# A change to a kernel

A Trainium2 kernel in raw Bass. Each change is traced through the code before it is run; then its result is given, and at the end why.

## The inputs

From the reference program:

~~~python
D_MODEL = 1024
BATCH = 1
SEQ = 256
DEPTH = 2
DA_HEADS = 4
DA_HEAD_DIM = 64
DA_QK_WIDTH = DA_HEADS * 2 * DA_HEAD_DIM
DA_WIDTH = DA_HEADS * 2 * DA_HEAD_DIM
MLA_HEADS = 8
MLA_Q_RANK = 256
MLA_KV_RANK = 128
MLA_NOPE = 64
MLA_ROPE = 32
MLA_V = 64
MLA_QK = MLA_NOPE + MLA_ROPE
MLA_WIDTH = MLA_HEADS * MLA_V
SSM_D_INNER = D_MODEL
SSM_HEAD_DIM = 64
SSM_HEADS = SSM_D_INNER // SSM_HEAD_DIM
SSM_GROUPS = 4
SSM_STATE = 128
SSM_CONV = 4
SSM_CHUNK = 128
SSM_CONV_DIM = SSM_D_INNER + 2 * SSM_GROUPS * SSM_STATE
FFN_DIM = 2816
FFN_CONV = 3
REL_BUCKETS = 32
REL_MAX_DIST = 128
ROPE_THETA = 10000.0
Q_BLOCK = 128
EPS = 1e-6
_IN_SIZES = (DA_QK_WIDTH, DA_QK_WIDTH, DA_WIDTH, MLA_Q_RANK, MLA_KV_RANK, MLA_ROPE,
             SSM_D_INNER, SSM_CONV_DIM, SSM_HEADS, 3 * D_MODEL)
IN_COLS = sum(_IN_SIZES)
_IN_OFFSETS = tuple(int(v) for v in np.cumsum(_IN_SIZES)[:-1])
f32 = jnp.float32
MEM_LEN = 256
HEAD_DIM = 64
N_CONV_GROUPS = 6
CONV_WIDTH = 31
N_Q_HEADS = 6
def setup_inputs(seed=0):
    out = dict(first_inputs(seed))
    for name, value in second_inputs(seed + 1).items():
        if name != "x":
            out[name + "_2"] = value
    return out
def setup_inputs(seed=0):
    import zlib
    import numpy as np
    out = dict(_drawn_inputs(seed))
    spreads = {}
    factors = {'norm_mix': 3.55,
     'norm_ffn': 2.746,
     'da_q_norm': 8.0,
     'da_k_norm': 8.0,
     'da_subln': 7.075,
     'mla_q_a_norm': 8.0,
     'mla_kv_a_norm': 8.0,
     'mla_q_norm': 8.0,
     'mla_k_norm': 8.0,
     'ssm_conv_b': 4.984,
     'ssm_d': 3.295,
     'ssm_norm': 5.755,
     'ffn_conv_b': 3.103,
     'ffn1_norm_2': 5.519,
     'mix_norm_2': 4.972,
     'conv_b_2': 3.063,
     'conv_ln_g_2': 5.706,
     'conv_ln_b_2': 6.28,
     'swa_q_norm_2': 8.0,
     'swa_k_norm_2': 8.0,
     'swa_sinks_2': 36.6,
     'mem_norm_2': 8.0,
     'mem_q_norm_2': 8.0,
     'mem_k_norm_2': 8.0,
     'ffn2_norm_2': 6.052}
    for name, (base, spread) in spreads.items():
        noise = np.random.default_rng([zlib.crc32(name.encode()), seed]).standard_normal(out[name].shape)
        drawn = base * np.exp(spread * noise) if base else spread * noise
        out[name] = __import__('jax').numpy.asarray(drawn.astype(out[name].dtype))
    for name, factor in factors.items():
        out[name] = (out[name] * factor).astype(out[name].dtype)
    return out
~~~

## The kernel

This version passes the check below. Parts that the changes do not touch are left out, as marked.

~~~python
from contextlib import ExitStack
import numpy as np
import concourse.bass as bass
from concourse import mybir
F32 = mybir.dt.float32
I32 = mybir.dt.int32
F32R = mybir.dt.float32r
ALU = mybir.AluOpType
ACT = mybir.ActivationFunctionType
AX = mybir.AxisListType.X
P = 128
T = 256
NC = T // P
D = 1024
KD = D // P
# ... lines 16 to 20 left out
RING = 3
TURN = RING if RING % 2 == 0 else 2 * RING
UNIT = KD * P
SLOT = 3 * UNIT
TPS = 24
# ... lines 26 to 28 left out
    steps = [("scores", "", 0), ("scores", "", 1)]
# ... lines 30 to 44 left out
    after = [[] for _ in projs]
    last = {key: projs.index(("proj", *of)) for key, of in norms}
    for key, _ in norms:
        after[last[key]] += [("sq", *key)]
        after[last[key] + 1] += [("sum", *key), ("rs", *key)]
    for key, rope in ropes:
# ... lines 51 to 61 left out
XBC_EARLY = 2
# ... lines 63 to 65 left out
MLA = [s for n in range(4) for s in proj("uq", 2 * n, 2 * n + 1) + Z[2 * n]
# ... lines 67 to 74 left out
def steps1a(layer):
    early = proj("cq", 0, 1) + proj("ckv", 0) + proj("krdt", 0) + proj("qk", *range(8)) + proj("va", 0, 1)
    steps = spread(early + MLA + proj("xbc", *range(XBC_EARLY)),
# ... lines 78 to 96 left out
    if layer == 0:
        made = [("bias", "", b) for b in range(1, BUCKETS)]
# ... lines 99 to 112 left out
BUCKETS = 32
BIAS_EARLY = 4
GATES = deal(proj("gate", *range(8, 24)), GATES_AT)
BRANCH_A = [[("branch", "brA", k) for k in range(4 * n, 4 * n + 4)] for n in range(2)]
STEPS1B = ([("silu", "", 0)] + GATES[0] + [("dt", "", 0)]
# ... lines 118 to 120 left out
           + [s for j in range(8) for s in ([("decay", "", j + 1)] if j < 7 else [])
              + ([("sum", "ssm", j // 2 - 1), ("rs", "ssm", j // 2 - 1)] if j % 2 == 0 and j else [])
              + GATES[11 + j] + (BRANCH_A[j - 6] if j > 5 else [])
              + [("y", "", j)] + ([("gates", "", 0)] if j == 5 else [])
              + ([("sq", "ssm", j // 2)] if j % 2 else [])]
# ... lines 126 to 131 stand in the diff
    return [("conv", "", n)]
def after_each(steps, more):
    out, n = [], 0
    for s in steps:
# ... lines 136 to 152 left out
def ranges(blocks, first_tile):
    at, t = {}, first_tile
    for kind, j, n in blocks:
        at[kind, j] = (t, t + n)
        t += n
    return at, t
def used_marks(blocks, tiles, first_tile, end):
    marks, before = {}, first_tile
    real = [b for b in blocks if b[0] != ""]
    for kind, j, n in real:
        t1 = tiles[kind, j][1] if (kind, j, n) != real[-1] else end
        marks[kind, j] = (t1, t1 - before)
        before = t1
# ... lines 166 to 168 left out
def numbered(steps, *wanted):
    return {s: i for i, s in enumerate(s for s in steps if s[0] in wanted)}
# ... lines 171 to 177 stand in the diff
        self.slots = -(-self.end // TPS)
        self.used = used_marks(self.mix, self.tiles, 0, self.slots * TPS)
        self.a_slots = max(self.tiles[kind, j][1] for step, kind, j in self.a if step in ("proj", "ada")) // TPS + RING
        self.nseq = {s[1:]: i for s, i in numbered(order, "sq").items()}
# ... lines 182 to 186 left out
PLANS = [Plan1(l) for l in range(LAYERS)]
# ... lines 188 to 194 left out
def columns(*fields):
    at, n = {}, 0
    for name, width in fields:
        at[name] = n
# ... lines 199 to 205 left out
                      ("ln_b", 3), ("qn", 1), ("kn", 1), ("sinks", 6), ("mem_norm", 8), ("mqn", 1),
                      ("mkn", 1), ("ffn2_norm", 8), ("final_norm", 8))
# ... lines 208 to 220 stand in the diff
        x = sb("x", [P, KD, T])
        h = sb("h", [P, KD, T])
        ones = sb("ones", [P, P])
        eps = sb("eps", [P, 1])
# ... lines 225 to 228 left out
        def sb1(name, shape):
            return first_block.enter_context(nc.sbuf_tensor(name, shape, F32))
        cos1, sin1, bias = sb1("cos1", [P, T]), sb1("sin1", [P, T]), sb1("bias", [P, 4, 384])
# ... lines 232 to 248 stand in the diff
            if len(shape) == 2:
                return v.rearrange("p (a b) -> p a b", a=shape[0])
            return v.rearrange("p (a b c) -> p a b c", a=shape[0], b=shape[1])
        sems = {}
        scope, chain, scope_name = [ctx], {}, {"n": 0, "now": ""}
        def S(name):
            if name not in sems:
                sems[name] = scope[-1].enter_context(nc.semaphore(name + scope_name["now"]))
            return sems[name]
        full = [S(f"slot_full{i}") for i in range(RING)]
# ... lines 259 to 282 left out
        class Engine:
            def __init__(self, eng, name):
                self.e, self.sem, self.name = eng, S(name + "_chain"), name
            def link(self, ins):
                chain[self.name] = chain.get(self.name, 0) + 1
                ins.then_inc(self.sem, 1)
                self.e.wait_ge(self.sem, chain[self.name])
        sum_bank = bank[6]
        def next_squares(act, tag, done):
            for j in range(KD):
                if done is not None:
                    act.wait_ge(*done(j))
                act.activation(h[:, j, :], x[:, j, :], ACT.Square).then_inc(S(tag + "_next_squares"), 1)
            act.wait_ge(S(tag + "_next_squares"), KD)
        def next_sum(pe, tag, j):
            pe.wait_ge(S(tag + "_next_squares"), j + 1)
            pe.matmul(sum_bank[:, 0:T], ones[:, :], h[:, j, :], start=j == 0,
                      stop=j == KD - 1).then_inc(S(tag + "_next_sum"), 1)
        def fetch(sp, g):
            sp.dma_start(ring[:, g % RING, :], A["w"][g]).then_inc(full[g % RING], 16)
        def stream_loop(sp, first, last, sem, value, step, also=None):
            rounds = (last - first) // RING
            with sp.Fori(0, rounds) as i:
                for u in range(RING):
                    sp.wait_ge(sem, i * (RING * step) + (value + u * step))
                    if also is not None:
                        sp.wait_ge(also, i * (RING * step) + (value + u * step))
                    sp.dma_start(ring[:, (first + u) % RING, :], A["w"][bass.ds(i * RING + (first + u), 1)]
                                 ).then_inc(full[(first + u) % RING], 16)
            for g in range(first + rounds * RING, last):
                sp.wait_ge(sem, value + (g - first) * step)
                if also is not None:
                    sp.wait_ge(also, value + (g - first) * step)
# ... lines 316 to 321 stand in the diff
                    seen.add(g)
                    pe.wait_ge(full[g % RING], 16 * (g // RING + 1))
        def norm_pe(pe, tag, ps, hbuf=h):
# ... lines 325 to 329 left out
        def norm_act(act, a, tag, ps, src, hbuf=h, rs=rs_x):
            for j in range(0, KD, 2):
                act.activation(hbuf[:, j:j + 2, :], src[:, j:j + 2, :], ACT.Square).then_inc(S(tag + "_squares"), 1)
# ... lines 333 to 337 left out
        def refine(dve, v, ps, rs, spare, width, read, count):
            dve.scalar_tensor_tensor(spare, ps, width * EPS, rs, ALU.add, ALU.mult).then_inc(read, 1)
# ... lines 340 to 342 left out
        def norm_dve(dve, v, tag, ps, src, weight, dst, last, hbuf=h, rs=rs_x):
# ... lines 344 to 353 left out
        def ffn_pe(pe, tag, conv, final):
            def narrow_pass(j, half, w_, part, start, stop, waits=()):
                for k in range(KD):
                    for name in waits:
                        pe.wait_ge(S(tag + name), k + 1)
                    c0 = half * UNIT + k * P
# ... lines 360 to 362 left out
            def wide_high(j, half, waits=()):
                for k in range(KD):
                    for name in waits:
                        pe.wait_ge(S(tag + name), k + 1)
                    c0 = half * UNIT + k * P
# ... lines 368 to 533 left out
        def ffn(tag, base, conv, weight, shift, finish, more, load=None, final=None):
# ... lines 535 to 647 left out
        def mixer1(layer):
            plan, base = PLANS[layer], BASE1[layer]
            NSEQ, RSEQ, TSEQ, ASEQ, TILES1, USED1 = plan.nseq, plan.rseq, plan.tseq, plan.aseq, plan.tiles, plan.used
# ... lines 651 to 661 stand in the diff
            vaf, vbf = cut(4 * T, (4, T)), cut(4 * T, (4, T))
            rows = cut(1024, (2, 512))
# ... lines 664 to 668 left out
            used["at"] = keep
            qk, vat, vbt = cut(8 * T, (8, T)), cut(4 * T, (2, 512)), cut(4 * T, (2, 512))
            cq, ckv = cut(2 * T, (2, T)), cut(T)
            qb, kb = cut(8 * T, (8, T)), cut(8 * T, (8, T))
# ... lines 673 to 679 stand in the diff
            NORM = {("cq", 0): (slice(0, P), ones[:, :], cq[:, 0:2, :], 256, "qan"),
                    ("ckv", 0): (slice(0, P), ones[:, :], ckv, 128, "kvan")}
            for n in range(2):
                NORM["q", n] = (slice(0, P), C("ones64", P), qk[:, 2 * n:2 * n + 2, :], 64, "qn")
# ... lines 684 to 689 left out
            def flat(ap):
                return ap.rearrange("p a t -> p (a t)") if len(ap.shape) == 3 else ap
            def norm_sq_act(act, key):
                n = NSEQ[key]
                parts, _, src, _, _ = NORM[key]
                if n >= 2:
                    act.wait_ge(S("norm_done"), n - 1)
                w_ = flat(src).shape[-1]
                act.activation(sqb[parts, n % 2, 0:w_], flat(src), ACT.Square).then_inc(S("squares"), 1)
            def norm_sum_pe(pe, key):
                n = NSEQ[key]
                parts, matrix, src, _, name = NORM[key]
                w_ = flat(src).shape[-1]
                row_norm_pe(pe, n, parts, matrix, sqb[parts, n % 2, 0:w_], name in ("qan", "ssm_norm"))
            def norm_rs_act(act, a, key):
                n = NSEQ[key]
                parts, _, src, width, name = NORM[key]
                w_ = T if name in ("qan", "ssm_norm") else flat(src).shape[-1]
# ... lines 708 to 714 left out
            def norm_apply_dve(dve, v, key):
                n = NSEQ[key]
                parts, _, src, width, name = NORM[key]
                dve.wait_ge(S("rs_ready"), n + 1)
                w_ = T if name in ("qan", "ssm_norm") else flat(src).shape[-1]
# ... lines 720 to 727 left out
                else:
                    f = flat(src)
# ... lines 730 to 736 stand in the diff
            def first_half():
                with nc.Block() as block:
                    @block.sync
                    def _(sp):
# ... lines 741 to 756 left out
                        stream_loop(sp, base + RING, base + plan.a_slots, S("tiles_used"), TPS, TPS)
                    @block.tensor
                    def _(pe):
# ... lines 760 to 764 left out
                    def _(act):
# ... lines 766 to 773 left out
                    def _(pool):
# ... lines 775 to 782 left out
                    def _(dve):
# ... lines 784 to 857 left out
            def ada_pe(pe, pair, k):
# ... lines 859 to 861 left out
                t0, t1 = TILES1[pair, k]
                need(pe, seen, base, t0, t1)
                for r in range(4):
                    t = t0 + 4 * r
                    assert t // TPS == (t + 3) // TPS
                    c0 = t % TPS * P
                    m = pe.matmul(bank[3 + i % 2][32 * r:32 * r + 32, :], cact[:, k, :],
                                  ring[:, (base + t // TPS) % RING, c0:c0 + 4 * P], start=k == 0, stop=k == KD - 1,
                                  skip_group_check=True)
                m.then_inc(S("tiles_used"), USED1[pair, k][1])
            def ada_of(pair):
# ... lines 873 to 878 stand in the diff
                        if (kind, j) == ("m0", 6):
                            for k in range(KD):
                                next_sum(pe, "s", k)
                        ada_pe(pe, kind, j)
                    elif step == "adat":
# ... lines 884 to 887 left out
                        if i >= 1:
                            pe.wait_ge(S("tp_free"), i)
# ... lines 890 to 893 left out
                    elif step in ("proj", "branch"):
                        t0, t1 = TILES1[kind, j]
# ... lines 896 to 899 left out
                        else:
# ... lines 901 to 903 left out
                                pe.wait_ge(S("pj_free"), len(pj_index))
                            else:
# ... lines 906 to 911 stand in the diff
                        if kind in ("uq", "uk"):
                            m_rows = 96
                        if kind == "uq":
                            if j == 0:
                                norm_ready(pe, ("cq", 0))
                            src = [cq[:, k, :] for k in range(2)]
                        elif kind in ("uk", "uv"):
                            if (kind, j) == ("uk", 0):
# ... lines 920 to 950 stand in the diff
                        i = RSEQ[kind, j]
                        norm_ready(pe, ("m" + kind, j))
# ... lines 953 to 957 left out
                    elif step == "vt":
                        i = TSEQ[step, kind, j]
                        pe.wait_ge(S("pj_free"), 1 + (pj_index["va", 3] if kind == "va" else pj_index["uv", 3]))
                        if i >= 1:
                            pe.wait_ge(S("tp_free"), i)
# ... lines 963 to 1016 left out
                    elif step == "xt":
                        i = TSEQ[step, kind, j]
                        pe.wait_ge(S("tp_free"), i)
                        c, first = (j // 2, 4 * (j % 2)) if j < 4 else (0, 8)
# ... lines 1021 to 1048 left out
                    elif step == "y":
# ... lines 1050 to 1056 left out
                        for hh in range(2):
                            r = 2 * j + hh
                            out_rows, cols = slice(64 * hh, 64 * hh + 64), slice(64 * r, 64 * r + 64)
                            M = seg[:, j % 2, hh, :]
                            pe.matmul(ov[out_rows, 0:P], xt[:, 0, cols], M[:, 0:P], start=True, stop=True,
                                      skip_group_check=True)
                            pe.matmul(ov[out_rows, P:T], xt[:, 1, cols], M[:, P:T], start=True, stop=False,
                                      skip_group_check=True)
# ... lines 1065 to 1070 stand in the diff
                        trig_act(act)
                        act.wait_ge(S("x_in"), 16)
                        next_squares(act, "s", None)
                    elif step == "start":
                        start_act(act, a)
                    elif step == "adat":
                        i = ASEQ[kind]
                        act.wait_ge(S("tiles_used"), USED1[kind, KD - 1][0])
                        if i >= 2:
                            act.wait_ge(S("tp_ready"), TSEQ[[s for s in TSEQ if s[0] == "adat"][i - 2]] + 1)
                        act.activation(rows[:, i % 2, :], bank[3 + i % 2][:, :], ACT.Copy).then_inc(S("ada_kept"), 1)
                    elif step == "proj":
                        i = pj_index[kind, j]
                        act.wait_ge(S("tiles_used"), USED1[kind, j][0])
# ... lines 1085 to 1091 left out
                        act.activation(dst[0:m_rows, :], bank[i % 2][0:m_rows, 0:T], ACT.Copy).then_inc(S("pj_free"), 1)
                    elif step == "sq":
                        blocks = {"q": [("qk", 2 * j + 1)], "k": [("qk", 2 * j + 5)], "cq": [("cq", 1)],
# ... lines 1095 to 1104 left out
                    elif step == "vt":
                        i = TSEQ[step, kind, j]
                        act.wait_ge(S("tp_ready"), i + 1)
                        act.activation((vat if kind == "va" else vbt)[:, j, :], bank[5][:, :],
                                       ACT.Copy).then_inc(S("tp_free"), 1)
# ... lines 1110 to 1115 left out
                    elif step == "turn" and head_of(j) is not None:
                        n = head_of(j)
                        act.wait_ge(S("tp_ready"), TSEQ[step, kind, j] + 1)
                        if n >= 2:
                            act.wait_ge(S("pv_done"), n - 1)
                        act.activation(pt[:, n % 2, 0:384], bank[5][:, 0:384], ACT.Copy).then_inc(S("tp_free"), 1)
                    elif step == "values" and head_of(j) is not None:
                        n = head_of(j)
                        if n < 4 or n % 2:
                            o = n if n < 4 else 4 + (n - 4) // 2
# ... lines 1126 to 1131 stand in the diff
                            act.activation(v_, v_, ACT.Silu).then_inc(S("xc_silu"), 1)
                        for n in range(4):
                            v_ = flat(z[:, 2 * n:2 * n + 2, :])
                            act.activation(v_, v_, ACT.Silu).then_inc(S("z_silu"), 1)
                        act.preload_act_table_set("natural_log_exp_and_others")
                    elif step == "gates":
                        for n in range(8) if j == 0 else range(8, 12):
# ... lines 1139 to 1146 stand in the diff
                        a.link(act.activation(dtt[HR, :], dtt[HR, :], ACT.Exp, scale=-1.0))
                        act.activation(dtt[HR, :], dtt[HR, :], ACT.Ln, bias=ones[HR, 0:1]).then_inc(S("dt_ln"), 1)
                        act.wait_ge(S("cs_ready"), 1)
                        act.activation(wend[HR, 0:P], cs[HR, 0:P], ACT.Exp, scale=-1.0,
                                       bias=cs[HR, P - 1:P]).then_inc(S("w_exp"), 1)
                    elif step == "dt" or step == "xt":
# ... lines 1153 to 1160 left out
                        ins.then_inc(S("tp_free"), 1)
                    elif step == "cb":
                        act.wait_ge(S("st_ready"), j + 1)
                        act.activation(prev[:, j, :], bank[6][:, 0:T], ACT.Copy).then_inc(S("st_free"), 1)
# ... lines 1165 to 1173 left out
            def steps_dve(dve, v, steps):
                for step, kind, j in steps:
# ... lines 1176 to 1181 left out
                    elif step == "adat":
                        at, pair = ada_of(kind)
# ... lines 1184 to 1186 left out
                        m_ = mods[:, at, 16 * pair:16 * pair + 16]
# ... lines 1188 to 1192 left out
                        if pair != 1:
                            nw, c0 = (("norm_mix", 8), None, ("norm_ffn", 0))[pair]
# ... lines 1195 to 1240 left out
                    elif step == "prob":
# ... lines 1242 to 1251 left out
                        else:
                            v.link(dve.tensor_scalar(rc[:, 1, :], rc[:, 1, :], lamc[:, 4:5], None, ALU.mult))
                            for c, cols in enumerate((slice(0, 128), slice(128, 384))):
# ... lines 1255 to 1260 stand in the diff
                        v.link(dve.tensor_scalar(dt[HR, :], cs[HR, :], 0.0, None, ALU.max))
                        dve.scalar_tensor_tensor(dtt[HR, :], cs[HR, :], -1.0, cs[HR, :], ALU.mult,
# ... lines 1263 to 1272 left out
                        dve.tensor_tensor(wend[HR, 0:P], wend[HR, 0:P], dt[HR, 0:P], ALU.mult).then_inc(S("w_ready"), 1)
# ... lines 1274 to 1308 left out
                    elif step == "branch":
                        n = br_index[kind, j]
                        i = n + len(pj_index)
                        ps = bank[i % 2][:, 0:T]
                        dve.wait_ge(S("tiles_used"), USED1[kind, j][0])
                        if kind == "out":
                            dve.scalar_tensor_tensor(x[:, j, :], ps, mod[:, 16 + j:17 + j], x[:, j, :], ALU.mult,
                                                     ALU.add).then_inc(S("br_free"), 1)
                            continue
                        dve.wait_ge(S("gate_sig"), (8 * ("brA", "brB", "brC").index(kind) + j) // 2 + 1)
                        if kind == "brA":
                            dve.tensor_tensor(merged[:, j, :], gates[:, j, :], ps, ALU.mult).then_inc(S("br_free"), 1)
                        else:
                            i = j + (8 if kind == "brC" else 0)
                            if i >= 2:
                                dve.wait_ge(S("merged"), i - 1)
                            dve.tensor_tensor(tmp[:, i % 2, :], gates[:, (8 if kind == "brB" else 16) + j, :], ps,
# ... lines 1326 to 1336 stand in the diff
                @block.sync
                def _(sp):
                    stream_loop(sp, base + plan.a_slots, base + plan.slots + RING, S("tiles_used"),
# ... lines 1340 to 1363 stand in the diff
                        if step == "branch" and kind in ("brB", "brC"):
                            n = br_index[kind, j]
                            i = j + (8 if kind == "brC" else 0)
                            pool.wait_ge(S("br_free"), n + 1)
                            if i >= 8:
                                pool.wait_ge(S("merged"), i - 7)
                            pool.tensor_tensor(merged[:, j, :], merged[:, j, :], tmp[:, i % 2, :],
# ... lines 1371 to 1377 stand in the diff
            memh, rs_m = cut(8 * T, (8, T)), cut(T)
            mk, mvf, mvt = cut(2 * T, (2, T)), cut(2 * T, (2, T)), cut(2 * T, (2, T))
# ... lines 1380 to 1382 left out
            ropet = cut(512)
# ... lines 1384 to 1393 left out
            NORM = {"mk": (mk, ["mkn", "mkn"]), "qa": (qk[:, 0:2, :], ["qn", "qn"]),
# ... lines 1395 to 1399 left out
            base, seen = BASE2[layer], set()
            def flat(ap):
                return ap.rearrange("p a t -> p (a t)") if len(ap.shape) == 3 else ap
# ... lines 1403 to 1414 left out
            with nc.Block() as block:
                @block.sync
                def _(sp):
                    stream_loop(sp, base + NJ + RING, base + NJ + MIX2_SLOTS + RING, S("tiles_used"), TPS, TPS)
                @block.tensor
                def _(pe):
                    norm_pe(pe, "mm", bank[2], memh)
                    for step, kind, j in STEPS2:
                        if step == "proj":
                            i = pj[kind, j]
                            t0, t1 = TILES2[kind, j]
# ... lines 1426 to 1439 left out
                            m.then_inc(S("tiles_used"), USED2[kind, j][1])
# ... lines 1441 to 1535 left out
                            act.wait_ge(S("tiles_used"), USED2[kind, j][0])
# ... lines 1537 to 1689 left out
                            dve.wait_ge(S("tiles_used"), USED2[kind, j][0])
# ... lines 1691 to 1693 left out
        def final_norm():
            with nc.Block() as block:
                @block.sync
                def _(sp):
# ... lines 1698 to 1702 left out
                def _(act):
                    norm_rs_of(act, Engine(act, "act"), "z", sum_bank, rs_x)
                @block.vector
                def _(dve):
# ... lines 1707 to 1711 left out
            return lambda sp: sp.dma_start(pars[n % 2][:, 0:NPAR2], A["par2"][n - LAYERS]).then_inc(S("params_in"), 16)
        for layer in range(LAYERS):
# ... lines 1714 to 1720 stand in the diff
                None if layer == 0 else next_params(LAYERS))
        first_block.close()
# ... lines 1723 to 1754 left out
def in_slots(tiles, dst):
    flat = [t for part in tiles for t in part]
# ... lines 1757 to 1762 left out
def layer1_tiles(I, l, dst):
    plan = PLANS[l]
    w = I["w_in"][l]
    cut = np.cumsum([0, 512, 512, 512, 256, 128, 32, 1024, 2048, 16, 3072])
# ... lines 1767 to 1775 left out
        "brA": tiles_of(I["w_branch_a"][l]), "brB": tiles_of(I["w_branch_b"][l]),
        "brC": tiles_of(I["w_branch_c"][l]), "out": tiles_of(I["w_out"][l]),
    }
    for pair in "m0", "m1", "m2", "n0":
        if (pair, 0) in plan.tiles:
            w_ = I["ada_w"][l + (pair[0] == "n")][:, 2048 * int(pair[1]):2048 * int(pair[1]) + 2048]
            source[pair] = tiles_of(w_).transpose(1, 0, 2, 3)
    tiles = [np.zeros((n, P, P), np.float32) if kind == "" else source[kind][:, j] for kind, j, n in plan.mix]
# ... lines 1784 to 1794 left out
    for name, key in (("norm_mix", "norm_mix"), ("norm_ffn", "norm_ffn"), ("subln", "da_subln"),
                      ("qan", "mla_q_a_norm"), ("kvan", "mla_kv_a_norm"), ("convb", "ssm_conv_b"),
                      ("ssm_norm", "ssm_norm")):
# ... lines 1798 to 1815 left out
    cut = np.cumsum([0, 384, 384, 384, 128, 128, 256])
# ... lines 1817 to 1824 left out
    tiles = (ffn_tiles(I["ffn1_w1_2"][l], I["ffn1_w3_2"][l], I["ffn1_w2_2"][l])
             + [source[kind][:, j] for kind, j, n in MIX2]
             + [np.zeros(((NJ + MIX2_SLOTS) * TPS - END2, P, P), np.float32)]
             + ffn_tiles(I["ffn2_w1_2"][l], I["ffn2_w3_2"][l], I["ffn2_w2_2"][l]))
# ... lines 1829 to 1833 left out
    for name, key in (("ffn1_norm", "ffn1_norm_2"), ("mix_norm", "mix_norm_2"), ("conv_b", "conv_b_2"),
                      ("ln_g", "conv_ln_g_2"), ("ln_b", "conv_ln_b_2"), ("mem_norm", "mem_norm_2"),
                      ("ffn2_norm", "ffn2_norm_2"), ("final_norm", "final_norm_2")):
        put(name, by_column(I[key][l]))
    put("conv_w", I["conv_w_2"][l].T.reshape(3, P, 31).transpose(1, 0, 2).reshape(P, 93))
    for name, key in (("qn", "swa_q_norm_2"), ("kn", "swa_k_norm_2"), ("mqn", "mem_q_norm_2"),
                      ("mkn", "mem_k_norm_2")):
# ... lines 1841 to 1879 left out
def layout(I):
    I = {k: np.asarray(v) for k, v in I.items()}
# ... lines 1882 to 1885 left out
    for n, key in (("pos1", "positions"), ("pos2", "positions_2")):
# ... lines 1887 to 1908 left out
~~~

## The check

Each version is built for the chip and then run in the instruction-level simulator with its race detector on. The run must end, and the outputs must be finite and agree with the reference within bounds. A version can fail by a data race, a semaphore race, a deadlock, NaN or inf, wrong values, a read of memory that it has not written, or a refusal by the build. The simulator fills memory that was never written with NaN and refuses most reads of bytes that still belong to an earlier tile. The race detector takes semaphore waits and drains, with what follows from them, as order. Queue order serves between TensorE's matmuls and transposes, except in the row-tile case below; on another engine it does not order a compute instruction's write after an earlier compute instruction's read, whatever the distance. It also counts as data races, when nothing orders them, two engines on one PSUM bank and 32-partition quadrant, reads included; two matmuls from different row tiles of one tiling mode into one bank and quadrant; and two Pool instructions in which different Q7 cores both read or both write the same 16 partitions, the cores being counted from each operand's start partition. A wait on an engine's compute instruction covers its earlier compute instructions. Most reads of SBUF or PSUM bytes last written under another tensor's name are refused, padding included.

## Change 1, to the kernel above

~~~diff
--- before.py
+++ after.py
@@ -126,6 +126,27 @@
            + [("branch", "brB", 0), ("branch", "brB", 1), ("sum", "ssm", 3), ("rs", "ssm", 3), ("gates", "", 1)]
            + [("branch", "brB", j) for j in range(2, 8)]
            + [("branch", b, j) for b in ("brC", "out") for j in range(8)])
+AHEAD = 2
+def split_units(steps):
+    units = []
+    for s in steps:
+        if s[0] == "branch":
+            if s[1] in ("brA", "brB") and s[2] % 2:
+                units[-1].append(s[1:])
+            else:
+                units.append([s[1:]])
+    return units
+def with_splits(steps, units):
+    early = {0: ("y", "", 3), 1: ("y", "", 4)}
+    after = {early[u]: [] for u in early}
+    for u in range(len(units)):
+        at = early[u] if u < AHEAD else ("proj" if units[u - AHEAD][-1][0] == "gate" else "branch", *units[u - AHEAD][-1])
+        after[at] = after.get(at, []) + [("wsplit", "", u)]
+    for at, step in [(("cb", "", 3), ("ysplit", "", 0)), (("y", "", 2), ("xsplit", "", 0)), (("y", "", 4), ("xsplit", "", 1)),
+                     (("y", "", 6), ("xsplit", "", 2)), (("branch", "brB", 3), ("xsplit", "", 3))] \
+            + [(("branch", "brC", min(k + 1, KD - 1)), ("msplit", "", k)) for k in range(KD)]:
+        after[at] = after.get(at, []) + [step]
+    return [s for step in steps for s in [step] + after.get(step, [])]
 WIDTH = {"uq": 2, "uk": 1, "uv": 1, "brA": 4, "brB": 4, "m0": 16, "m1": 16, "m2": 16, "n0": 16}
 CONV_TAPS = (0, 2, 6, 10, 14, 18, 22, 26, 31)
 def conv(n):
@@ -171,7 +192,9 @@
 class Plan1:
     def __init__(self, layer):
         self.a = steps1a(layer)
-        order = self.a + STEPS1B
+        self.units = split_units(STEPS1B)
+        self.b = with_splits(STEPS1B, self.units)
+        order = self.a + self.b
         self.mix = [(kind, j, j if step == "pad" else WIDTH.get(kind, 8)) for step, kind, j in order
                     if step in ("proj", "branch", "pad", "ada")]
         self.tiles, self.end = ranges(self.mix, 0)
@@ -208,13 +231,20 @@
 CON, NCON = columns(("ident", P), ("ones64", P), ("rot32", P), ("rot64", P), ("kr_put", P), ("causal", 384),
                     ("window", 384), ("tril", P), ("invf1", 1), ("invf2", 1), ("thr", 32), ("bidx", 32))
 NPARMAX = max(NPAR1, NPAR2)
+SPACE = 131 * 256
+XC_AT, Y_AT, MERGED_AT, HIGH_AT = 9 * T, 49 * T, 73 * T + 8, 98 * T + 96
+LOW1 = [("xc_low", XC_AT, 8 * T), ("y_low", Y_AT, 8 * T), ("merged_low", MERGED_AT, 8 * T),
+        ("w_high", HIGH_AT, AHEAD * UNIT), ("y_high", HIGH_AT + 8 * T, 8 * T), ("xc_high", HIGH_AT + 16 * T, 8 * T),
+        ("merged_high", HIGH_AT + 24 * T, 8 * T)]
 def build(nc, A, out):
     ctx = ExitStack()
     with ctx:
         def sb(name, shape, dt=F32):
             return ctx.enter_context(nc.sbuf_tensor(name, shape, dt))
         bank = [ctx.enter_context(nc.psum_tensor(f"bank{i}", [P, 512], F32)) for i in range(8)]
-        ring = sb("ring", [P, RING, SLOT])
+        with nc.sbuf_tensor("ring", [P, RING, SLOT], F32) as ring:
+            pass
+        ring_low = sb("ring_low", [P, RING, SLOT], F32R)
         con = sb("con", [P, NCON])
         pars = [sb(f"par{i}", [P, NPARMAX]) for i in range(2)]
         par = pars[0]
@@ -232,17 +262,25 @@
         cact = sb1("cact", [P, KD, 32])
         mods, acols = sb1("mods", [P, LAYERS, 48]), sb1("acols", [P, LAYERS, 16])
         work = {}
-        def open_work():
+        def open_work(low_views=()):
             phase = ExitStack()
             phases["n"] += 1
-            work["W"] = phase.enter_context(nc.sbuf_tensor(f"work{phases['n']}", [P, 119 * 256], F32))
+            at = 0
+            with nc.sbuf_tensor(f"work{phases['n']}", [P, SPACE], F32) as work["W"]:
+                pass
+            for name, start, n in sorted(low_views, key=lambda v: v[1]):
+                if start > at:
+                    phase.enter_context(nc.sbuf_tensor(f"work{phases['n']}_{at}", [P, start - at], F32))
+                work[name] = phase.enter_context(nc.sbuf_tensor(f"{name}{phases['n']}", [P, n], F32R))
+                at = start + n
+            phase.enter_context(nc.sbuf_tensor(f"work{phases['n']}_{at}", [P, SPACE - at], F32))
             return phase
         phases = {"n": 0}
         used = {"at": 0}
         def cut(n, shape=None):
             a = used["at"]
             used["at"] += n
-            assert used["at"] <= 119 * 256, used["at"]
+            assert used["at"] <= SPACE, used["at"]
             v = work["W"][:, a:a + n]
             if shape is None:
                 return v
@@ -316,6 +354,13 @@
                 fetch(sp, g)
         def tile(t, base):
             return ring[:, (base + t // TPS) % RING, t % TPS * P:t % TPS * P + P]
+        def pieces(tiles, base):
+            out, t = [], tiles[0]
+            while t < tiles[1]:
+                end = min(tiles[1], (t // TPS + 1) * TPS)
+                out.append((base + t // TPS, t % TPS * P, (end - t) * P, (t - tiles[0]) * P))
+                t = end
+            return out
         def need(pe, seen, base, t0, t1):
             for g in range(base + t0 // TPS, base + (t1 - 1) // TPS + 1):
                 if g not in seen:
@@ -651,11 +696,18 @@
             mod, acol = mods[:, layer, :], acols[:, layer, :]
             turned = lambda n: TSEQ["turn", "", 2 * n + 1 if n < 4 else n + 4]
             used["at"] = 0
-            krdt, z, xc = cut(T), cut(8 * T, (8, T)), cut(16 * T, (16, T))
+            krdt, z = cut(T), cut(8 * T, (8, T))
+            assert used["at"] == XC_AT
+            xc = cut(16 * T, (16, T))
             gates_at = used["at"]
             gates = cut(24 * T, (24, T))
+            assert used["at"] == Y_AT
             ya, yb = cut(4 * T, (4, T)), cut(4 * T, (4, T))
-            lamc, tmp256 = cut(8), cut(T)
+            y_low, y_high, xc_low, xc_high, merged_low, merged_high = [
+                work[name][:, :].rearrange("p (a t) -> p a t", a=8) for name in
+                ("y_low", "y_high", "xc_low", "xc_high", "merged_low", "merged_high")]
+            w_high = work["w_high"][:, :].rearrange("p (a t) -> p a t", a=AHEAD)
+            lamc = cut(8)
             sqb, rsb = cut(1024, (2, 512)), cut(1024, (2, 512))
             keep = used["at"]
             used["at"] = gates_at
@@ -673,7 +725,7 @@
             probs, pt = cut(1152, (3, 384)), cut(768, (2, 384))
             xh = cut(2 * (T + 3), (2, T + 3))
             nm, sm, rc = cut(4, (2, 2)), cut(4, (2, 2)), cut(4, (2, 2))
-            ropet = cut(512)
+            ropet, tmp256 = cut(512), cut(T)
             def p1(name, j=0, parts=slice(0, P)):
                 return par[parts, PAR1[name] + j:PAR1[name] + j + 1]
             R96 = slice(0, 96)
@@ -730,7 +782,7 @@
                     col = lamc[:, 5:6] if name == "subln" else p1(name, 0, parts)
                     dve.scalar_tensor_tensor(f, f, col, rsb[parts, n % 2, 0:f.shape[-1]], ALU.mult,
                                              ALU.mult).then_inc(S("norm_done"), 1)
-            order = plan.a + STEPS1B
+            order = plan.a + plan.b
             pj_index = {(k, j): i for i, (k, j) in enumerate((k, j) for st, k, j in order if st == "proj")}
             br_index = {(k, j): i for i, (k, j) in enumerate((k, j) for st, k, j in order if st == "branch")}
             seen = set()
@@ -873,6 +925,46 @@
                 return (layer + (pair[0] == "n")), int(pair[1])
             def norm_ready(eng, *keys):
                 eng.wait_ge(S("norm_done"), max(NSEQ[k] for k in keys) + 1)
+            units = plan.units
+            unit_of = {b: n for n, blocks in enumerate(units) for b in blocks}
+            unit_tiles = [(TILES1[blocks[0]][0], TILES1[blocks[-1]][1]) for blocks in units]
+            by_pool = lambda n: units[n][0][0] == "gate"
+            made = lambda n: len(pieces(unit_tiles[n], base))
+            high_count = lambda n: sum(made(m) for m in range(n) if by_pool(m) == by_pool(n))
+            low_count = lambda n: sum(made(m) for m in range(n))
+            high_sem = lambda n: S("w_high_pool" if by_pool(n) else "w_high")
+            def weights_free(eng, n):
+                if n >= AHEAD:
+                    eng.wait_ge(S("tiles_used"), USED1[units[n - AHEAD][-1]][0])
+            def weights_low(dve, n):
+                for i, (g, c0, cols, at) in enumerate(pieces(unit_tiles[n], base)):
+                    dve.wait_ge(high_sem(n), high_count(n) + i + 1)
+                    dve.tensor_tensor(ring_low[:, g % RING, c0:c0 + cols], ring[:, g % RING, c0:c0 + cols],
+                                      w_high[:, n % AHEAD, at:at + cols], ALU.subtract).then_inc(S("w_low"), 1)
+            def split_product(pe, b, ps, high, low):
+                n, (t0, t1) = unit_of[b], TILES1[b]
+                first = b in (("out", 0), ("gate", 8))
+                pe.wait_ge(high_sem(n), high_count(n) + made(n))
+                if b == ("brA", 0):
+                    pe.wait_ge(S("y_low"), 2)
+                if b == ("brC", 0):
+                    pe.wait_ge(S("xc_low"), 4)
+                wide = range(t1 - t0)
+                order = [(p_, k) for p_ in range(3) for k in wide] if b != ("out", 0) else \
+                    [(p_, k) for k in wide for p_ in range(3)]
+                waited = False
+                for i, (p_, k) in enumerate(order):
+                    if p_ == 2 and not waited:
+                        pe.wait_ge(S("w_low"), low_count(n) + made(n))
+                        waited = True
+                    if first and p_ < 2:
+                        name = ("m_" if b[0] == "out" else "h_") + ("low" if p_ else "high")
+                        pe.wait_ge(S(name), k + 1)
+                    c0 = (t0 + k - unit_tiles[n][0]) * P
+                    g, r0 = (base + (t0 + k) // TPS) % RING, (t0 + k) % TPS * P
+                    w_ = ring_low[:, g, r0:r0 + P] if p_ == 2 else w_high[:, n % AHEAD, c0:c0 + P]
+                    m = pe.matmul(ps, w_, (low if p_ == 1 else high)[:, k, :], start=i == 0, stop=i == len(order) - 1)
+                m.then_inc(S("tiles_used"), USED1[b][1])
             def steps_pe(pe, steps):
                 for step, kind, j in steps:
                     if step == "ada":
@@ -906,6 +998,15 @@
                                 pe.wait_ge(S("br_free"), n - 1)
                         ps = bank[i % 2]
                         need(pe, seen, base, t0, t1)
+                        if (kind, j) in unit_of:
+                            high, low = {"brA": lambda: (y_high[:, 0:4, :], y_low[:, 0:4, :]),
+                                         "brB": lambda: (y_high[:, 4:8, :], y_low[:, 4:8, :]),
+                                         "brC": lambda: (xc_high, xc_low),
+                                         "out": lambda: (merged_high, merged_low)}[kind]()
+                            split_product(pe, (kind, j), ps[:, 0:T], high, low)
+                            if kind == "out" and j >= 2:
+                                next_sum(pe, "b", j - 2)
+                            continue
                         m_rows = P
                         if kind == "krdt":
                             m_rows = 48
@@ -920,31 +1021,17 @@
                                 norm_ready(pe, ("ckv", 0))
                                 pe.wait_ge(S("pj_free"), pj_index["krdt", 0] + 1)
                             src = [ckv]
-                        elif kind == "brA":
-                            src = [ya[:, k, :] for k in range(4)]
-                        elif kind == "brB":
-                            src = [yb[:, k, :] for k in range(4)]
-                        elif kind == "brC":
-                            if j == 0:
-                                norm_ready(pe, ("ssm", 3))
-                            src = [xc[:, k, :] for k in range(8)]
-                        elif kind == "out":
-                            src = [merged[:, k, :] for k in range(8)]
                         else:
                             src = [h[:, k, :] for k in range(8)]
                         for k, rhs in enumerate(src):
                             if step == "proj" and i == 0:
                                 pe.wait_ge(S("m_h"), k + 1)
-                            if kind == "out" and j == 0:
-                                pe.wait_ge(S("merged"), 8 + k + 1)
                             m = pe.matmul(ps[0:m_rows, 0:T], tile(t0 + k, base)[:, 0:m_rows], rhs, start=k == 0,
                                           stop=k == len(src) - 1 and kind != "uk")
                         if kind == "uk":
                             m = pe.matmul(ps[0:96, 0:T], C("kr_put", 96, 0, slice(0, 32)), krdt[0:32, :],
                                           start=False, stop=True)
                         m.then_inc(S("tiles_used"), USED1[kind, j][1])
-                        if kind == "out" and j >= 2:
-                            next_sum(pe, "b", j - 2)
                     elif step == "sum":
                         norm_sum_pe(pe, (kind, j))
                     elif step == "rope":
@@ -1065,6 +1152,9 @@
                             m = pe.matmul(ov[out_rows, P:T], prev[:, r // 4, r % 4 * 64:r % 4 * 64 + 64],
                                           cme[:, j % 2, hh, :], start=False, stop=True, skip_group_check=True)
                         m.then_inc(S("y_ready"), 1)
+            def square_of_x(act, j):
+                act.wait_ge(S("br_free"), br_index["out", j] + 1)
+                act.activation(h[:, j, :], x[:, j, :], ACT.Square).then_inc(S("b_next_squares"), 1)
             def steps_act(act, a, steps):
                 for step, kind, j in steps:
                     if step == "trig":
@@ -1126,6 +1216,23 @@
                             act.wait_ge(S("pv_done"), n + 1)
                             act.activation((ya if n < 4 else yb)[:, o % 4, :], bank[6 + o % 2][:, 0:T],
                                            ACT.Copy).then_inc(S("ov_free"), 1)
+                    elif step == "wsplit" and not by_pool(j):
+                        weights_free(act, j)
+                        for g, c0, cols, at in pieces(unit_tiles[j], base):
+                            act.wait_ge(full[g % RING], 16 * (g // RING + 1))
+                            act.activation(w_high[:, j % AHEAD, at:at + cols], ring[:, g % RING, c0:c0 + cols],
+                                           ACT.Copy).then_inc(high_sem(j), 1)
+                    elif step == "ysplit":
+                        for n, src in enumerate((ya, yb)):
+                            act.activation(flat(y_high[:, 4 * n:4 * n + 4, :]), flat(src),
+                                           ACT.Copy).then_inc(S("y_high"), 1)
+                    elif step == "xsplit":
+                        norm_ready(act, ("ssm", j))
+                        act.activation(flat(xc_high[:, 2 * j:2 * j + 2, :]), flat(xc[:, 2 * j:2 * j + 2, :]),
+                                       ACT.Copy).then_inc(S("xc_high"), 1)
+                    elif step == "msplit":
+                        act.wait_ge(S("merged"), KD + j + 1)
+                        act.activation(merged_high[:, j, :], merged[:, j, :], ACT.Copy).then_inc(S("m_high"), 1)
                     elif step == "silu":
                         for n in range(8):
                             v_ = flat(xc[:, 2 * n:2 * n + 2, :])
@@ -1139,8 +1246,9 @@
                             v_ = flat(gates[:, 2 * n:2 * n + 2, :])
                             act.wait_ge(S("pj_free"), pj_index["gate", 2 * n + 1] + 1)
                             act.activation(v_, v_, ACT.Sigmoid).then_inc(S("gate_sig"), 1)
-                        if j == 0:
-                            act.preload_act_table_set("natural_log_exp_and_others")
+                        act.preload_act_table_set("natural_log_exp_and_others")
+                    elif step == "branch" and kind == "out" and j:
+                        square_of_x(act, j - 1)
                     elif step == "dt" and j == 0:
                         act.activation(na[HR, :], p1("alog", 0, HR), ACT.Exp).then_inc(S("a_exp"), 1)
                         act.wait_ge(S("dt_abs"), 1)
@@ -1255,6 +1363,22 @@
                                 ins = dve.scalar_tensor_tensor(pb[:, cols], pb[:, cols], rc[:, 1, c:c + 1],
                                                                probs[:, (j - 1) % 3, cols], ALU.mult, ALU.add)
                             ins.then_inc(S("prob_ready"), 1)
+                    elif step == "wsplit":
+                        weights_low(dve, j)
+                    elif step == "ysplit":
+                        for n, src in enumerate((ya, yb)):
+                            dve.wait_ge(S("y_high"), n + 1)
+                            dve.tensor_tensor(flat(y_low[:, 4 * n:4 * n + 4, :]), flat(src),
+                                              flat(y_high[:, 4 * n:4 * n + 4, :]), ALU.subtract).then_inc(S("y_low"), 1)
+                    elif step == "xsplit":
+                        dve.wait_ge(S("xc_high"), j + 1)
+                        pair = slice(2 * j, 2 * j + 2)
+                        dve.tensor_tensor(flat(xc_low[:, pair, :]), flat(xc[:, pair, :]), flat(xc_high[:, pair, :]),
+                                          ALU.subtract).then_inc(S("xc_low"), 1)
+                    elif step == "msplit":
+                        dve.wait_ge(S("m_high"), j + 1)
+                        dve.tensor_tensor(merged_low[:, j, :], merged[:, j, :], merged_high[:, j, :],
+                                          ALU.subtract).then_inc(S("m_low"), 1)
                     elif step == "dt" and j == 0:
                         raw = krdt[HR, :]
                         v.link(dve.tensor_scalar(cs[HR, :], raw, p1("dtb", 0, HR), None, ALU.add))
@@ -1326,11 +1450,16 @@
                                               ALU.mult).then_inc(S("br_free"), 1)
             HR = slice(32, 48)
             used["at"] = keep
-            xt, bmt, xw = cut(2048, (2, 1024)), cut(512), cut(1024)
+            xt = cut(2048, (2, 1024))
+            assert used["at"] == MERGED_AT, used["at"]
+            merged = cut(8 * T, (8, T))
+            bmt, xw = flat(merged[:, 0:2, :]), flat(merged[:, 2:6, :])
             prev, cbm = cut(1024, (4, T)), cut(1024, (4, T))
             seg, ec, cme = cut(1024, (2, 2, T)), cut(512, (2, 2, P)), cut(512, (2, 2, P))
-            merged, tmp = cut(2048, (8, T)), cut(512, (2, T))
-            dt, dtt, cs, wend, na, dcol = cut(T), cut(T), cut(T), cut(T), cut(1), cut(80)
+            cs, na, dcol = cut(T), cut(1), cut(80)
+            dt, dtt = [flat(cme[:, n, :, :]) for n in range(2)]
+            wend, tmp = flat(ec[:, 0, :, :]), seg[:, 0, :, :]
+            assert used["at"] <= HIGH_AT, used["at"]
             first_half()
             free_stale()
             with nc.Block() as block:
@@ -1340,24 +1469,32 @@
                                 TPS * (plan.a_slots - RING + 1), TPS)
                 @block.tensor
                 def _(pe):
-                    steps_pe(pe, STEPS1B)
+                    steps_pe(pe, plan.b)
                     for j in range(KD - 2, KD):
                         next_sum(pe, "b", j)
                     pe.wait_ge(S("b_next_sum"), KD)
                 @block.scalar
                 def _(act):
-                    steps_act(act, Engine(act, "act"), STEPS1B)
-                    act.preload_act_table_set("natural_log_exp_and_others")
-                    next_squares(act, "b", lambda j: (S("br_free"), br_index["out", j] + 1))
+                    steps_act(act, Engine(act, "act"), plan.b)
+                    square_of_x(act, KD - 1)
+                    act.wait_ge(S("b_next_squares"), KD)
                 @block.gpsimd
                 def _(pool):
-                    pool.wait_ge(S("tp_free"), TSEQ["dt", "", 1] + 1)
-                    pool.tensor_tensor(xw.rearrange("p (r d) -> p r d", r=16),
-                                       xt[:, 0, :].rearrange("p (r d) -> p r d", r=16),
-                                       dcol[:, 64:80].unsqueeze(2).to_broadcast([P, 16, 64]),
-                                       ALU.mult).then_inc(S("xw_ready"), 1)
-                    pool.wait_ge(S("z_silu"), 4)
-                    for step, kind, j in STEPS1B:
+                    for step, kind, j in plan.b:
+                        if step == "dt" and j == 1:
+                            pool.wait_ge(S("tp_free"), TSEQ["dt", "", 1] + 1)
+                            pool.tensor_tensor(xw.rearrange("p (r d) -> p r d", r=16),
+                                               xt[:, 0, :].rearrange("p (r d) -> p r d", r=16),
+                                               dcol[:, 64:80].unsqueeze(2).to_broadcast([P, 16, 64]),
+                                               ALU.mult).then_inc(S("xw_ready"), 1)
+                        if step == "y" and j == 0:
+                            pool.wait_ge(S("z_silu"), 4)
+                        if step == "wsplit" and by_pool(j):
+                            weights_free(pool, j)
+                            for g, c0, cols, at in pieces(unit_tiles[j], base):
+                                pool.wait_ge(full[g % RING], 16 * (g // RING + 1))
+                                pool.tensor_copy(w_high[:, j % AHEAD, at:at + cols],
+                                                 ring[:, g % RING, c0:c0 + cols]).then_inc(high_sem(j), 1)
                         if step == "y":
                             pool.wait_ge(S("y_done"), j + 1)
                             pool.tensor_tensor(xc[:, j, :], xc[:, j, :], z[:, j, :], ALU.mult).then_inc(S("gated"), 1)
@@ -1371,7 +1508,7 @@
                                                ALU.add).then_inc(S("merged"), 1)
                 @block.vector
                 def _(dve):
-                    steps_dve(dve, Engine(dve, "dve"), STEPS1B)
+                    steps_dve(dve, Engine(dve, "dve"), plan.b)
                     dve.wait_ge(S("br_free"), len(br_index))
         def mixer2(layer):
             used["at"] = 0
@@ -1714,7 +1851,7 @@
             next_scope()
             par = pars[layer % 2]
             mod, acol = mods[:, layer, :], acols[:, layer, :]
-            with open_work():
+            with open_work(LOW1):
                 mixer1(layer)
             ffn("f", BASE1[layer] + PLANS[layer].slots, True, lambda j: acol[:, 8 + j:9 + j],
                 lambda j: mod[:, 24 + j:25 + j], lambda j: mod[:, 40 + j:41 + j], RING,
~~~

### Trace

1. Hunks in order.
   - Step lists: `AHEAD`, `split_units`, `with_splits` add steps wsplit, ysplit, xsplit, msplit.
   - `Plan1`: `self.b`, with `order` built from it.
   - Constants: `SPACE`, `LOW1`.
   - `ring` is released at once and `ring_low` (F32R) takes its place. `open_work` does the same for `W` and the low/high views.
   - `pieces` is added.
   - `mixer1` cuts: `tmp256` moves. The second half overlays bmt/xw on merged, dt/dtt on cme, wend on ec, tmp on seg.
   - PE: `split_product` replaces the branch matmuls. Waits on ("ssm", 3) and `merged` go.
   - ACT and DVE: split steps, and `square_of_x` for `next_squares`.
   - Pool: xw moves into the loop at ("dt", 1), the `z_silu` wait to ("y", 0).

2. Units. `split_units` takes only "branch" steps. brA pairs give units 0-3, brB pairs 4-7, brC 8-15, out 16-23. A pair is 2*4 tiles, a brC or out block 8, so each unit is 8*128 = 1024 columns = `UNIT`, one row of `w_high`. No unit begins with "gate", so `by_pool` is always false, the Pool wsplit never runs, and `high_sem` is always "w_high".

3. Layout in units of T = 256. krdt 1 + z 8 = 9 (`XC_AT`). xc ends at 25, gates at 49 (`Y_AT`), ya/yb at 57. lamc, sqb and rsb give keep = 65T+8. xt ends at 73T+8 = `MERGED_AT`. merged ends at 81T+8, prev/cbm 89T+8, seg 93T+8, ec 95T+8, cme 97T+8, cs 98T+8, na and dcol 98T+89, under `HIGH_AT` = 98T+96. The four high buffers end at 130T+96, under 131T. Each view therefore overlays what its name says, provided the pieces are placed back to back. Every piece is a multiple of 32 bytes (16T+8 floats, 17T+88 floats), which suits a 32-byte step.

4. Space. ring 9216, x and h 4096, work 33536, con 1602, ones, eps, cos/sin/bias 2048, cact 256, mods and acols 128: 51011 floats, 204044 bytes. The SBUF page of the Trainium skill leaves about 208 KiB. About 8,800 bytes remain for `pars` and left-out tensors; parameter tables of a few hundred floats each fit. The exact total cannot be formed from the printed lines.

5. Does any read of `ring` or `ring_low` meet the other name's bytes? The DMA writes a whole slot as ring, ACT and DVE read ring, and DVE writes the unit's own columns as ring_low. PE then reads `ring_low[:, g, r0:r0 + P]` only for p_ == 2, and the other passes read `w_high`. No later read of those columns uses ring before the next DMA fills the slot. That DMA waits on `tiles_used`, which PE raises after its w_low pass, so the ACT read and DVE write precede it.

6. `w_high` reuse: ACT at unit 2 waits `USED1[units[0][-1]][0]`, i.e. brA 1 finished. PE had waited `w_low >= low_count(0) + made(0)`, so DVE's read of row 0 is finished too. Middle, unit 9 (brC 1): it waits for brB 7. Last, unit 23 (out 7): emitted after out 5, waits for out 5. Each holds.

7. Can ACT hang at wsplit 0, after y 3, before PE has freed a slot? PE needs only projections that ACT has already evacuated. The weights lie behind the gates of `GATES[15..17]`; with 8 tiles a gate, up to five (six if units do not straddle slots) still leave slot s-3 used. `GATES_AT` is left out, but 16 gates over those positions make that few likely. wsplit 2 waits on PE brA 1, which needs unit 0's low part from DVE at y 3 and `y_low` 2. Both come earlier in the lists.

8. ysplit follows cb 3. ACT reads ya/yb with no wait on norm_done. Could the subln result be unfinished? The attention buffers (pt, probs, vat) exist only in the first half's cuts, so the attention belongs to `first_half`, whose block has ended, and those norms likely with it. The subln step list itself is left out. DVE waits `y_high` n+1 and subtracts in place; PE brA 0 waits `y_low` 2, which covers both high halves. brB reads the same buffers later on PE.

9. xsplit 0..3 sit after y 2, y 4, y 6, brB 3; sum/rs of ssm 0..3 come at j = 2, 4, 6 and after brB 1, each earlier. ACT waits `norm_ready(("ssm", j))`, then DVE waits `xc_high` j+1 and writes xc_low over the same pair. brC 0 waits `xc_low` 4, which replaces the removed norm wait.

10. msplit k: ACT waits `merged` 8+k+1, the count Pool reaches at brC k. It is emitted after brC 1 for k = 0, after brC 4 for k = 3, after brC 7 for k = 6 and 7. DVE waits `m_high` and writes merged_low in place. PE out 0 loops k outer: p 0 waits m_high k+1, p 1 waits m_low k+1, p 2 uses high again. The removed `merged` wait is implied.

11. Overlays. DVE first writes merged[0], which was bmt, at brA 0 after `tiles_used` of brA 0; the earlier state matmuls on PE are covered. tmp over seg[:, 0]: first written at brB 0, after y 6 on PE. dt/dtt/wend over cme/ec: the decay writes follow the transposes into dcol as far as the printed waits show. The decay lines and the place of decay 0 are left out.

12. `tmp256` now sits at float 28570..28826 (65T+8 plus 35T, 1920, 518, 12, 512), inside y_high (27232..29280). A use in the second half would clash with ACT's copy. No printed second-half line uses the name; its uses are left out.

13. End: ACT at out j squares x of j-1 after `br_free`. PE after out j needs square j-2, made at ACT's out j-1, whose preceding wsplit waits on PE only up to out j-2. At j = 2, 5 and 7 no cycle forms. `square_of_x(act, KD - 1)` supplies the eighth. The table preload now comes after both gates steps; Copy is in every set.

14. Operands: F32R is written by ACT Copy and DVE subtract, with both matmul operands F32R, 256 columns, one bank. All start at partition 0. Dropping low*low loses only second-order error.

15. Weighing: nothing printed fails. The riskiest access is the in-place `ring_low` write against the DMA refill, closed by `m.then_inc(S("tiles_used"), USED1[b][1])` after the w_low wait. What remains is unseen: tmp256's uses, decay's place and the parameter sizes. The forecast is that the version passes.

Verdict before the run: it passes the check (chance of passing: 77 in 100).

### Result

The version passed the check. It also gave the right result on a Trainium2 chip.

## Why change 1 passed

A near version deadlocked:

~~~text
DeadlockException: Deadlock detected!
simulate(): machine quiescent with 17 timeline(s) still parked — deadlock:
  Core 0: ACT waits for PE, PE waits for ACT.
  The program has branches, so an instruction said to be still to come may never run.
  Core 0: ACT is stuck at I-3801 (EventSemaphore, just before kernel.py:1220): tiles_used_1 (Sem108) is 1208 and must be >= 12
~~~

From that version to this one:

~~~diff
--- before.py
+++ after.py
@@ -1153,4 +1153,7 @@
                                           cme[:, j % 2, hh, :], start=False, stop=True, skip_group_check=True)
                         m.then_inc(S("y_ready"), 1)
+            def square_of_x(act, j):
+                act.wait_ge(S("br_free"), br_index["out", j] + 1)
+                act.activation(h[:, j, :], x[:, j, :], ACT.Square).then_inc(S("b_next_squares"), 1)
             def steps_act(act, a, steps):
                 for step, kind, j in steps:
@@ -1244,6 +1247,7 @@
                             act.wait_ge(S("pj_free"), pj_index["gate", 2 * n + 1] + 1)
                             act.activation(v_, v_, ACT.Sigmoid).then_inc(S("gate_sig"), 1)
-                        if j == 0:
-                            act.preload_act_table_set("natural_log_exp_and_others")
+                        act.preload_act_table_set("natural_log_exp_and_others")
+                    elif step == "branch" and kind == "out" and j:
+                        square_of_x(act, j - 1)
                     elif step == "dt" and j == 0:
                         act.activation(na[HR, :], p1("alog", 0, HR), ACT.Exp).then_inc(S("a_exp"), 1)
@@ -1473,6 +1477,6 @@
                 def _(act):
                     steps_act(act, Engine(act, "act"), plan.b)
-                    act.preload_act_table_set("natural_log_exp_and_others")
-                    next_squares(act, "b", lambda j: (S("br_free"), br_index["out", j] + 1))
+                    square_of_x(act, KD - 1)
+                    act.wait_ge(S("b_next_squares"), KD)
                 @block.gpsimd
                 def _(pool):
~~~

The tightest place is the tail of the `out` blocks. There PE, after `out` j ≥ 2, runs `next_sum(pe, "b", j - 2)` and so waits for `b_next_squares` of j - 1. ACT must also copy the weights of later units, and `weights_free` makes unit n wait for PE to finish unit n - 2.

In the passing version ACT makes square j - 1 at its own step `out` j, before the `wsplit` that follows. After `out` 2, PE needs square 0. ACT makes it at `out` 1, after waits on nothing later than `out` 0 and `out` 1.

The near version made all squares after `steps_act` had ended. PE finishes `out` 2 and stops for square 0, while ACT goes on to the `wsplit` emitted after `out` 3 (unit 21), which waits for `out` 3. PE never reaches it. The message puts ACT in a `tiles_used` wait with PE in the cycle. The printed ">= 12" is already met by 1208, so it is likely cut short; 1216, one 8-tile block more, would fit. PE's own wait is not printed, so its instruction is inferred.

The deciding rule comes from the code: each engine meets its waits in list order, and these two lists must not need each other's later steps.

The trace in hindsight. Step 13 decided it: it names square j-2, made at `out` j-1, and a preceding `wsplit` that waits on PE only up to `out` j-2. Recounting supports it. The layout ends (98T+89 and 130T+96), 51011 floats, the remainder of about 8,800 bytes and `tmp256` at 28570 all recount correctly. Step 7 leaned on a guess about the left-out `GATES_AT`. Steps 4, 8, 11 and 12 left open the parameter sizes, the subln steps, where decay stands and the uses of `tmp256`; the pass settles these for this build.

To carry over. When a change adds per-step waits on one engine for another's progress, walk the last few trips of both engines' lists, including work deferred until after a loop, and check that every value waited for is produced before the producer waits for a later step of the waiter.
